# A change to a kernel

A Trainium2 kernel in Tile. Each change is traced through the code before it is run; then its result is given, and at the end why.

## The inputs

From the reference program:

~~~python
D_MODEL = 2048
BATCH = 1
SEQ = 512
DEPTH = 1
DN_HEADS = D_MODEL // 256
DN_HEAD_DIM = 128
DN_DIM = DN_HEADS * DN_HEAD_DIM
CONV_WIDTH = 4
CHUNK = 64
DF_HEADS = D_MODEL // 512
DF_HEAD_DIM = 128
DF_DIM = DF_HEADS * 2 * DF_HEAD_DIM
Q_BLOCK = 128
NUM_BUCKETS = 32
MAX_DISTANCE = 128
D_FF = 4 * D_MODEL
IN_COLS = 4 * DN_DIM + 2 * DN_HEADS + 3 * DF_DIM
MIX_WIDTH = DN_DIM + DF_DIM
kernel_name = "hybrid_gdn_diffattn_block"
_drawn_inputs = setup_inputs
def setup_inputs(seed: int = 0) -> dict:
    key = jax.random.key(seed)
    ks = jax.random.split(key, 20)
    f32 = jnp.float32
    nrm = lambda k, shape, s: jax.random.normal(k, shape, f32) * s
    x = jax.random.normal(ks[0], (BATCH, SEQ, D_MODEL), f32)
    attn_norm = 1.0 + nrm(ks[1], (DEPTH, D_MODEL), 0.02)
    w_in = nrm(ks[2], (DEPTH, D_MODEL, IN_COLS), D_MODEL ** -0.5)
    conv_w = nrm(ks[3], (DEPTH, CONV_WIDTH, 3 * DN_DIM), CONV_WIDTH ** -0.5)
    a_log = jnp.log(jax.random.uniform(ks[4], (DEPTH, DN_HEADS), f32, 1.0, 16.0))
    dt = jnp.exp(jax.random.uniform(ks[5], (DEPTH, DN_HEADS), f32, math.log(1e-3), math.log(1e-1)))
    dt_bias = dt + jnp.log(-jnp.expm1(-dt))
    dn_norm = 1.0 + nrm(ks[6], (DEPTH, DN_HEAD_DIM), 0.02)
    lambda_q1 = nrm(ks[7], (DEPTH, DF_HEAD_DIM), 0.1)
    lambda_k1 = nrm(ks[8], (DEPTH, DF_HEAD_DIM), 0.1)
    lambda_q2 = nrm(ks[9], (DEPTH, DF_HEAD_DIM), 0.1)
    lambda_k2 = nrm(ks[10], (DEPTH, DF_HEAD_DIM), 0.1)
    df_norm = 1.0 + nrm(ks[11], (DEPTH, 2 * DF_HEAD_DIM), 0.02)
    rel_bias = nrm(ks[12], (NUM_BUCKETS, DF_HEADS), 0.2)
    w_o = nrm(ks[13], (DEPTH, MIX_WIDTH, D_MODEL), MIX_WIDTH ** -0.5)
    mlp_norm = 1.0 + nrm(ks[14], (DEPTH, D_MODEL), 0.02)
    w_up = nrm(ks[15], (DEPTH, D_MODEL, D_FF), D_MODEL ** -0.5)
    w_down = nrm(ks[16], (DEPTH, D_FF, D_MODEL), D_FF ** -0.5)
    final_norm = 1.0 + nrm(ks[17], (D_MODEL,), 0.02)
    return {"x": x, "attn_norm": attn_norm, "w_in": w_in, "conv_w": conv_w,
            "a_log": a_log, "dt_bias": dt_bias, "dn_norm": dn_norm,
            "lambda_q1": lambda_q1, "lambda_k1": lambda_k1,
            "lambda_q2": lambda_q2, "lambda_k2": lambda_k2, "df_norm": df_norm,
            "rel_bias": rel_bias, "w_o": w_o, "mlp_norm": mlp_norm,
            "w_up": w_up, "w_down": w_down, "final_norm": final_norm}
def setup_inputs(seed=0):
    import zlib
    import numpy as np
    out = dict(_drawn_inputs(seed))
    spreads = {}
    factors = {'dn_norm': 7.644,
     'lambda_k1': 3.53,
     'lambda_q2': 3.444,
     'df_norm': 5.601,
     'mlp_norm': 3.393,
     'final_norm': 2.819}
    for name, (base, spread) in spreads.items():
        noise = np.random.default_rng([zlib.crc32(name.encode()), seed]).standard_normal(out[name].shape)
        drawn = base * np.exp(spread * noise) if base else spread * noise
        out[name] = __import__('jax').numpy.asarray(drawn.astype(out[name].dtype))
    for name, factor in factors.items():
        out[name] = (out[name] * factor).astype(out[name].dtype)
    return out
~~~

## The kernel

This version passes the check below. Parts that the changes do not touch are left out, as marked.

~~~python
import math
from contextlib import ExitStack, nullcontext
from itertools import chain
import numpy as np
import concourse.bass as bass
import concourse.tile as tile
from concourse import mybir
from concourse._compat import with_exitstack
from concourse.masks import make_identity
F32 = mybir.dt.float32
F32R = mybir.dt.float32r
AF = mybir.ActivationFunctionType
ALU = mybir.AluOpType
AX = mybir.AxisListType.X
P = 128
S = 512
NT = S // P
D = 2048
KD = D // P
NH = 8
NF = 4
DFF = 8192
NB = 32
NEG = -1.0e30
@with_exitstack
def hybrid_block(ctx: ExitStack, tc: tile.TileContext, x, attn_norm, w_in, conv_w, a_log, dt_bias,
                 dn_norm, lq1, lk1, lq2, lk2, df_norm, rel_bias, w_o, mlp_norm, w_up, w_down,
                 final_norm, onehot, out):
    nc = tc.nc
    V, A, G, T = nc.vector, nc.scalar, nc.gpsimd, nc.tensor
    cp = ctx.enter_context(tc.tile_pool(name="cp", bufs=1))
    mp = ctx.enter_context(tc.tile_pool(name="mp", bufs=1))
    bp = ctx.enter_context(tc.tile_pool(name="bp", bufs=1))
    dp = ctx.enter_context(tc.tile_pool(name="dp", bufs=1, space=bass.MemoryType.DRAM))
    ps = ctx.enter_context(tc.tile_pool(name="ps", bufs=1, space=bass.MemoryType.PSUM))
    BUFS = {"p": 10, "x": 2, "w": 8, "m": 2, "u": 16, "raw": 6, "hi": 3, "lo": 3}
    uid = [0]
    def big(tag, shape, dt=F32, nm=None):
        uid[0] += 1
        return bp.tile(shape, dt, tag=tag, bufs=BUFS[tag], name=f"{nm or tag}_{uid[0]}")
    def small(n, nm="sm", dt=F32):
        uid[0] += 1
        return mp.tile([P, n], dt, tag=f"small{n}", bufs=8, name=f"{nm}_{uid[0]}")
    def acc():
        uid[0] += 1
        return ps.tile([P, 512], F32, tag="acc", bufs=4, name=f"acc_{uid[0]}")
    def bank():
        uid[0] += 1
        return ps.tile([P, 512], F32, tag="s", bufs=4, name=f"s_{uid[0]}")
    sps = bank
    def flat(t):
        return t.rearrange("p c s -> p (c s)")
    def quad(t):
        return t.rearrange("p (c s) -> p c s", c=NT)
    xt = []
    for t in range(NT):
# ... lines 57 to 61 left out
        xt.append(row)
    def sumsq(src, col, on_act):
        junk = big("m", [P, 512], nm="junk")
        if on_act:
            return A.activation(junk, src, AF.Square, accum_out=col)
        else:
            return V.scalar_tensor_tensor(junk, src, 1.0, src, op0=ALU.mult, op1=ALU.mult, accum_out=col)
    xss = []
    floor = {}
# ... lines 71 to 74 left out
    ident = cp.tile([P, P], F32, name="ident")
    make_identity(nc, ident)
    ones = cp.tile([P, P], F32, name="ones")
    G.memset(ones, 1.0)
    upper = cp.tile([P, P], F32, name="upper")
    G.affine_select(upper, ones, [[1, P]], ALU.is_ge, 0.0, base=0, channel_multiplier=-1)
    slow = cp.tile([P, P], F32, name="slow")
    G.affine_select(slow, ones, [[-1, P]], ALU.is_gt, 0.0, base=0, channel_multiplier=1)
    flip = cp.tile([P, P], F32, name="flip")
    G.affine_select(flip, ones, [[1, P]], ALU.is_equal, 0.0, base=-(P - 1), channel_multiplier=1)
    mhalf = cp.tile([P, 16], F32, name="mhalf")
    G.memset(mhalf, -0.5)
    vrow = cp.tile([39, P], F32, name="vrow")
    for a, n, src in ((0, 16, attn_norm), (16, 16, mlp_norm), (32, 1, dn_norm), (33, 2, df_norm),
                      (35, 1, lq1), (36, 1, lk1), (37, 1, lq2), (38, 1, lk2)):
        A.dma_start(out=vrow[a:a + n, :], in_=src.rearrange("o (k p) -> (o k) p", p=P))
    crow = cp.tile([96, P], F32, name="crow")
    A.dma_start(out=crow, in_=conv_w[0].rearrange("j (k p) -> (j k) p", p=P))
    pv = sps()
    T.transpose(pv[:, 0:39], vrow, ident[:39, :39])
    vec = cp.tile([P, 39], F32, name="vec")
# ... lines 96 to 98 left out
    cw = cp.tile([P, 96], F32, name="cw")
    V.tensor_scalar(cw, pc[:, 0:96], 0.5, None, op0=ALU.mult)
    g_attn, g_mlp, g_dn = vec[:, 0:16], vec[:, 16:32], vec[:, 32:33]
    g_df = cp.tile([P, 2], F32, name="g_df")
    lam_init = 0.8 - 0.6 * math.exp(-0.3 * 0)
    V.tensor_scalar(g_df, vec[:, 33:35], 1.0 - lam_init, None, op0=ALU.mult)
    alb = cp.tile([P, 16], F32, name="alb")
    A.dma_start(out=alb[:, 0:8], in_=bass.AP(a_log.tensor, a_log.offset, [[0, P], [1, 8]]))
    A.dma_start(out=alb[:, 8:16], in_=bass.AP(dt_bias.tensor, dt_bias.offset, [[0, P], [1, 8]]))
    ea = cp.tile([P, 8], F32, name="ea")
    A.activation(ea, alb[:, 0:8], AF.Exp)
    lp = cp.tile([P, 2], F32, name="lp")
# ... lines 111 to 114 left out
    le = cp.tile([P, 2], F32, name="le")
    A.activation(le, plam[:, 0:2], AF.Exp)
    lam = cp.tile([P, 1], F32, name="lam")
    V.scalar_tensor_tensor(lam, le[:, 0:1], lam_init, le[:, 1:2], op0=ALU.add, op1=ALU.subtract)
    def behind(name):
        return tc.issue_after(floor[name].ins) if name in floor else nullcontext()
    def rsqrt(dst, src, n, scale, eps):
        t = small(n, "rs")
        r = V.tensor_scalar(t, src, scale, eps, op0=ALU.mult, op1=ALU.add)
        G.tensor_tensor(dst, t, mhalf[:, 0:n], op=ALU.pow)
        return r
    def load_w(src, shape, chain=True, tag="raw"):
        raw = big(tag, [P, int(np.prod(shape[1:]))])
        with tc.issue_after(last_load[0].ins) if last_load[0] else nullcontext():
            d = nc.sync.dma_start(out=raw.rearrange("p (k n) -> p k n", k=shape[1]), in_=src)
        if chain:
            last_load[0] = d
        return raw
    last_load = [None]
    def parts(raw, k, tags=("hi", "lo")):
        n = raw.shape[1]
        hi, lo = (big(t, [P, n], F32R) for t in tags)
        with behind("square"):
            A.activation(hi, raw, AF.Copy)
        with behind("mean"):
            floor["lo"] = V.tensor_sub(lo, raw, hi.bitcast(F32))
        return tuple(z.rearrange("p (k n) -> p k n", k=k) for z in (hi, lo))
    def split(src, shape, tags=("hi", "lo"), tag="raw"):
        return parts(load_w(src, shape, tag=tag), shape[1], tags)
    def split_rows(psrc, scale):
        u = big("u", [P, 2, 512], F32R)
        hi, lo = u[:, 0, :], u[:, 1, :]
        if scale is None:
            A.activation(hi, psrc, AF.Copy)
            V.tensor_sub(lo, psrc, hi.bitcast(F32))
        else:
            A.activation(hi, psrc, AF.Identity, scale=scale)
            V.scalar_tensor_tensor(lo, psrc, scale, hi.bitcast(F32), op0=ALU.mult, op1=ALU.subtract)
        return hi, lo
    def to_feature_major(rows, rstd, scales):
        r = []
        for q in range(4):
            rq = []
            for t in range(NT):
                if t % 2 == 0:
                    z = big("p" if q == 3 else "w", [P, 2, 512], nm="un")
                if t % 2:
                    with behind("square" if q else "sum"):
                        A.activation(z[:, t % 2, :], rows[t][q], AF.Copy, scale=rstd[t])
                else:
                    with behind("mean" if q else "add"):
                        V.tensor_scalar(z[:, t % 2, :], rows[t][q], rstd[t], None, op0=ALU.mult)
                rq.append(z[:, t % 2, :])
            for k in range(4 * q, 4 * q + 4):
                pt = bank()
                for t in range(NT):
                    T.transpose(pt[:, t * P:(t + 1) * P], rq[t][:, (k % 4) * P:(k % 4 + 1) * P], ident)
                r.append(split_rows(pt, scales[:, k:k + 1]))
        return r
    def rms_cols(ss, n, eps):
        tot = small(n, "tot")
        V.tensor_reduce(tot, ss.rearrange("p (n q) -> p n q", n=n), axis=AX, op=ALU.add)
        rs = small(n, "rstd")
        floor["last mean"] = rsqrt(rs, tot, n, 1.0 / D, eps)
        return rs
    def cols_steps(po, w, col, act, parts_=1, tag="raw"):
        for u in range(2):
            hi, lo = split(w[u * 1024:(u + 1) * 1024, col:col + P].rearrange("(k p) n -> p k n", p=P), [P, 8, P], tag=tag)
            for j in range(8):
                k = u * 8 + j
                ah, al = act[k]
                T.matmul(po, lhsT=hi[:, j, :], rhs=ah, start=k == 0, stop=False)
                T.matmul(po, lhsT=hi[:, j, :], rhs=al, start=False, stop=False)
                T.matmul(po, lhsT=lo[:, j, :], rhs=ah, start=False, stop=k == KD - 1)
                if (j + 1) % (8 // parts_) == 0:
                    yield
    def rows_steps(po, w, col, n, act, ks=range(KD), by_token=0, done=None, ready=()):
        per = max(j for j in range(1, 1024 // n + 1) if len(ks) % j == 0)
        held = []
        def three(t, k, bh, bl):
            ah, al = act(k) if callable(act) else act[k]
            o = po[t][:, 0:n]
            st = slice(t * P, (t + 1) * P)
            T.matmul(o, lhsT=ah[:, st], rhs=bh, start=k == 0, stop=False)
            T.matmul(o, lhsT=ah[:, st], rhs=bl, start=False, stop=False)
            T.matmul(o, lhsT=al[:, st], rhs=bh, start=False, stop=k == KD - 1)
        for u in range(0, len(ks), per):
            r0 = ks[u] * P
            if callable(act):
                act(ks[u])
            if u // per < len(ready):
                hi, lo = ready[u // per]
            else:
                hi, lo = split(w[r0:r0 + per * P, col:col + n].rearrange("(k p) n -> p k n", p=P), [P, per, n])
            for j in range(per):
                k = ks[u + j]
                if u + j >= len(ks) - by_token:
                    held.append((k, hi[:, j, :], lo[:, j, :]))
                    continue
                for t in range(NT):
                    three(t, k, hi[:, j, :], lo[:, j, :])
                yield
        if held:
            for t in range(NT):
                for k, bh, bl in held:
                    three(t, k, bh, bl)
                done(t)
                yield
    def run(g, n=None):
        for i, _ in enumerate(g):
            if n is not None and i + 1 >= n:
                return
    def weave(steps, *streams):
        for _ in steps:
            for g in streams:
                next(g, None)
    def staggered(*streams):
        live, step = list(streams), 0
        while live:
            for e in list(live):
                if step >= e[0] and next(e[1], live) is live:
                    live.remove(e)
            step += 1
            yield
    W = w_in[0]
    C_Z, C_DQ, C_DK, C_DV = 3072, 4112, 5136, 6160
    first_z = [split(W[u * 256:(u + 1) * 256, C_Z:C_Z + 384].rearrange("(k p) n -> p k n", p=P), [P, 2, 384]) for u in range(2)]
    uT = to_feature_major(xt, [rms_cols(ss, 1, 1e-6) for ss in xss], g_attn)
    floor.clear()
    szscr = [dp.tile([P, 1024], F32, name=f"szscr_{i}") for i in range(NH // 2)]
    yscr = [dp.tile([P, 1024], F32, name=f"yscr_{i}") for i in range(KD // 2)]
    sz = [big("w", [P, 2, NT, P], nm="sz") for _ in range(4)]
    ab = cp.tile([P, NT, 16], F32, name="ab")
    for lo_h, nh in ((0, 3), (3, 3), (6, 2)):
        n = nh * P + (16 if lo_h == 6 else 0)
        po = [bank() if lo_h == 3 else acc() for _ in range(NT)]
# ... lines 251 to 262 left out
    NS = NH * NT
    beta = cp.tile([P, NH, NT], F32, name="beta")
    gg = cp.tile([P, NH, NT], F32, name="gg")
    bv = ab[:, :, 0:8].rearrange("p t h -> p h t")
    av = ab[:, :, 8:16].rearrange("p t h -> p h t")
    def s32(nm):
        uid[0] += 1
        return mp.tile([P, NH, NT], F32, tag="s32", bufs=6, name=f"{nm}_{uid[0]}")
    e1 = s32("e1")
    A.activation(e1, bv, AF.Exp, scale=-1.0)
    V.tensor_scalar(e1, e1, 1.0, None, op0=ALU.add)
    V.reciprocal(beta, e1)
    xa = s32("xa")
# ... lines 276 to 278 left out
    A.activation(ex, ex, AF.Exp, scale=-1.0)
    dd = s32("dd")
    V.tensor_scalar(dd, ex, 2.0, None, op0=ALU.add)
    V.reciprocal(dd, dd)
    V.tensor_mul(ex, ex, dd)
    s2 = s32("s2")
# ... lines 285 to 289 left out
    V.scalar_tensor_tensor(dd, ex, 2.0, dd, op0=ALU.mult, op1=ALU.mult)
    V.tensor_scalar(xa, xa, 0.0, None, op0=ALU.max)
# ... lines 292 to 294 left out
    dec = cp.tile([P, 3, NH, NT], F32, name="dec")
    gc = cp.tile([P, NS], F32, name="gc")
    gcscr = dp.tile([NS, P], F32, name="gcscr")
# ... lines 298 to 305 left out
    gcT = cp.tile([NS, P], F32, name="gcT")
    V.tensor_copy(gcT, pg[0:NS, 0:P])
    nc.sync.dma_start(out=gcscr, in_=gcT)
    rb = cp.tile([P, NF], F32, name="rb")
    G.memset(rb, 0.0)
    G.memset(rb[32:33, :], NEG)
    A.dma_start(out=rb[0:NB, :], in_=rel_bias)
    oh = big("m", [P, 383], nm="oh")
    A.dma_start(out=oh, in_=onehot)
# ... lines 315 to 318 left out
    rscr = dp.tile([NF, 383], F32, name="rscr")
    A.dma_start(out=rscr, in_=rrow)
    def conv_silu(po, tile_i, dst):
        z = big("x", [P, 2, 512], nm="cv")
        c, th = z[:, 0, :], z[:, 1, :]
        A.activation(c, po, AF.Identity, scale=cw[:, 72 + tile_i:73 + tile_i])
        for sft in (1, 2, 3):
            j = 3 - sft
            V.scalar_tensor_tensor(c[:, sft:], po[:, 0:512 - sft], cw[:, 24 * j + tile_i:24 * j + tile_i + 1],
                                   c[:, sft:], op0=ALU.mult, op1=ALU.add)
        A.activation(th, c, AF.Tanh)
        V.scalar_tensor_tensor(dst, quad(th), 1.0, quad(c), op0=ALU.add, op1=ALU.mult)
    def bc(col, n=P):
        return col.unsqueeze(2).to_broadcast([P, NT, n])
    def b4(nm, tag="w"):
        return big(tag, [P, 8, P], nm=nm)
    def half(i):
        return slice(4 * i, 4 * i + 4)
    def delta_proj(b, st):
        st.update(b=b, heads=(2 * b, 2 * b + 1), kq=[])
        for i, hd in enumerate(st["heads"]):
            for a, off in ((0, 1024), (1, 0), (2, 2048)):
                po = acc()
                yield from cols_steps(po, W, off + hd * P, uT, 2)
                if a == 0:
                    st["kq"].append(b4("kq", "p").rearrange("p (c a) s -> p c a s", a=2))
                if a == 2 and i == 0:
                    st["vT"] = b4("vT", "p")
                dst = st["vT"][:, half(i), :] if a == 2 else st["kq"][i][:, :, a, :]
                conv_silu(po, (8, 0, 16)[a] + hd, dst)
    def delta_tail(st):
# ... lines 350 to 403 left out
        mscr = dp.tile([8, 4, 32, 32], F32, name=f"mscr_{h0}")
        tscr = dp.tile([8, 4, 32, 32], F32, name=f"tscr_{h0}")
        for b in range(4):
            nc.sync.dma_start(out=mscr[:, b].rearrange("c r s -> r c s"), in_=dm[32 * b:32 * b + 32, :, 32 * b:32 * b + 32])
        L = big("m", [P, 1024], nm="L")
# ... lines 409 to 413 left out
        X = work[:, 0, :].rearrange("p (r s) -> p r s", r=8)
# ... lines 415 to 425 left out
        st.update(dm=dm, pT=pT, kdec=kdec, tscr=tscr, nbe=nbe, qn=qn)
        yield
    def delta_scan(st):
# ... lines 429 to 433 left out
        for _ in range(4):
# ... lines 435 to 437 left out
        R = b4("R")
        yield
        R = b4("R")
# ... lines 441 to 462 left out
        t1, R2 = t0, R
# ... lines 464 to 530 left out
        fac = small(8, "fac")
# ... lines 532 to 550 left out
    def attn_cols(hd, st):
        for a, c0 in (("k", C_DK), ("q", C_DQ)):
            for m in range(2):
                po = acc()
                yield from cols_steps(po, W, c0 + (2 * hd + m) * P, uT, 2)
                if m == 0:
                    st[a] = big("p", [P, 2, 512], nm="d" + a)
                A.activation(st[a][:, m, :], po, AF.Copy, scale=1.0 if a == "k" else P ** -0.5)
    def attn_values(pair, vt):
        po = [acc() for _ in range(NT)]
        yield from rows_steps(po, W, C_DV + pair * 512, 512, uT)
        for t in range(NT):
            if t % 2 == 0:
                vh = big("p", [P, 2, 512], F32R, nm="dvh")
                vl = big("p" if pair else "x", [P, 2, 512], F32R, nm="dvl")
            hi, lo = vh[:, t % 2, :], vl[:, t % 2, :]
            A.activation(hi, po[t], AF.Copy)
            V.tensor_sub(lo, po[t], hi.bitcast(F32))
            vt.append((hi, lo))
    def attention(hd, st, vt, keep=None):
        voff = hd % 2 * 256
        qT, kT = st["q"], st["k"]
        on = big("w", [P, NT, 256], nm="on")
# ... lines 574 to 600 left out
        def weights(i):
            nk = (i + 1) * P
            pt = sps()
            for kb in range(i + 1):
                T.transpose(pt[:, kb * P:(kb + 1) * P], blk[i]["e"][:, 0, kb * P:(kb + 1) * P], ident)
            z = big("w", [P, 2, 512], F32R, nm="at")
            A.activation(z[:, 0, 0:nk], pt[:, 0:nk], AF.Copy)
            V.tensor_sub(z[:, 1, 0:nk], pt[:, 0:nk], z[:, 0, 0:nk].bitcast(F32))
            blk[i]["z"] = z
# ... lines 610 to 646 left out
    def rel_bias_tiles():
        hank = big("m", [P, 2, 512], nm="hank")
        with tc.issue_after(last_load[0].ins):
            nc.sync.dma_start(out=hank.rearrange("p i (a b) -> p (i a) b", a=2),
                              in_=bass.AP(rscr.tensor, rscr.offset, [[1, P], [383, NF], [1, 256]]))
        bias = big("p", [P, NF, 256], nm="bias")
        for i in range(2):
            pb = bank()
            T.matmul(pb, lhsT=flip, rhs=hank[:, i, :], start=True, stop=True)
            V.tensor_copy(bias[:, 2 * i:2 * i + 2, :].rearrange("p a b -> p (a b)"), pb)
        return bias
# ... lines 658 to 672 left out
    def half_tile():
        return big("p", [P, 2, 2, 256], nm="hf")
    def two(src):
        z = big("w", [P, 2, 2, 256], F32R, nm="op")
        A.activation(z[:, 0], src, AF.Copy)
        V.tensor_sub(z[:, 1], src, z[:, 0].bitcast(F32))
        return z[:, 0], z[:, 1]
    def seven_steps(left, f):
        a11, a21, a12, a22 = left[0][:, 0], left[0][:, 1], left[1][:, 0], left[1][:, 1]
        f["a12"] = two(a12)
        yield
        f["a11"] = two(a11)
        z = big("m", [P, 2, 2, 256], nm="s12")
        s1, s2 = z[:, 0], z[:, 1]
        V.tensor_add(s1, a21, a22)
        yield
        f["s1"] = two(s1)
        V.tensor_sub(s2, s1, a11)
        yield
        f["s2"] = two(s2)
        s4 = s1
        V.tensor_sub(s4, a12, s2)
        yield
        f["s4"] = two(s4)
        s3 = s2
        V.tensor_sub(s3, a11, a21)
        yield
        f["s3"] = two(s3)
        yield
        f["a22"] = two(a22)
        yield
    def product(bank, fac, wts, first, last_):
        (ah, al), (bh, bl) = fac, wts
        for k in range(2):
            for t in range(2):
                st = slice(t * P, (t + 1) * P)
                T.matmul(bank[t], lhsT=ah[:, k, st], rhs=bh[:, k, :], start=first and k == 0, stop=False, skip_group_check=True)
                T.matmul(bank[t], lhsT=ah[:, k, st], rhs=bl[:, k, :], start=False, stop=False, skip_group_check=True)
                T.matmul(bank[t], lhsT=al[:, k, st], rhs=bh[:, k, :], start=False, stop=last_ and k == 1, skip_group_check=True)
    def block_steps(f, w, row0, rows):
        for p in range(2):
            def quarter(i, j):
                r0, c0 = row0 + 256 * i, 1024 * j + 512 * p
                return load_w(w[r0:r0 + 256, c0:c0 + 512].rearrange("(k p) n -> p k n", p=P), [P, 2, 512])
            def add(bank, half, cg, op=ALU.add):
                for t in range(2):
                    dst = rows[2 * half + t][cg]
                    if op == ALU.add:
                        V.tensor_add(dst, bank[t], dst)
                    else:
                        V.tensor_sub(dst, dst, bank[t])
            b21, b11, b12, b22 = quarter(1, 0), quarter(0, 0), quarter(0, 1), quarter(1, 1)
            Y = [bank(), bank()]
            product(Y, f["a12"], parts(b21, 2), True, True)
            add(Y, 0, p)
            yield
            X = [acc(), acc()]
            product(X, f["a11"], parts(b11, 2), True, False)
            add(X, 0, p)
            yield
            t1 = b11
            V.tensor_sub(t1, b12, b11)
            Z = [acc(), acc()]
            product(Z, f["s1"], parts(t1, 2), True, False)
            add(Z, 1, p + 2)
            yield
            t2 = t1
            V.tensor_sub(t2, b22, t1)
            product(X, f["s2"], parts(t2, 2), False, False)
            add(X, 0, p + 2)
            yield
            product(Z, f["s4"], parts(b22, 2), False, True)
            add(Z, 0, p + 2)
            yield
            t3 = b12
            V.tensor_sub(t3, b22, b12)
            product(X, f["s3"], parts(t3, 2), False, True)
            add(X, 1, p)
            add(X, 1, p + 2)
            yield
            t4 = b21
            V.tensor_sub(t4, t2, b21)
            Y = [bank(), bank()]
            product(Y, f["a22"], parts(t4, 2), True, True)
            add(Y, 1, p, ALU.subtract)
            yield
    mixT = {}
    def mix(k):
        if k not in mixT:
            k0 = k - k % 2
            if k0 == KD - 2:
                yt = last_y[0]
            else:
                yt = load_w(yscr[k0 // 2].rearrange("p (k n) -> p k n", k=2), [P, 2, 512]).rearrange("p (k n) -> p k n", k=2)
            for i in range(2):
                mixT[k0 + i] = split_rows(yt[:, i, :], None)
        return mixT[k]
    h = [[None] * 4 for _ in range(NT)]
    ss = small(16, "ss")
    def residual(cgp, po):
        xr = [load_w(x[0, 2 * i * P:2 * (i + 1) * P, cgp * 512:(cgp + 1) * 512].rearrange("(t p) n -> p t n", p=P), [P, 2, 512])
              for i in range(2)]
        def one(t):
            if cgp % 2 == 0:
                z = big("p", [P, 2, 512], nm="h")
                h[t][cgp], h[t][cgp + 1] = z[:, 0, :], z[:, 1, :]
            floor["last add"] = V.tensor_add(h[t][cgp], po[t], xr[t // 2][:, (t % 2) * 512:(t % 2 + 1) * 512])
            floor["last square"] = sumsq(h[t][cgp], ss[:, 4 * t + cgp:4 * t + cgp + 1], True)
        return one
    po = [[acc() for _ in range(NT)]]
    weave(rows_steps(po[0], w_o[0], 0, 512, mix, range(KD - 2)), att)
    run(att)
    po.append([bank() for _ in range(NT)])
    run(rows_steps(po[1], w_o[0], 512, 512, mix, range(KD - 2)))
    for c in range(2):
        run(rows_steps(po[c], w_o[0], c * 512, 512, mix, range(KD - 2, KD)))
        one = residual(c, po[c])
        for t in range(NT):
            one(t)
    po = [acc() for _ in range(NT)]
    run(rows_steps(po, w_o[0], 2 * 512, 512, mix))
    one = residual(2, po)
    for t in range(NT):
        one(t)
    po = [bank() for _ in range(NT)]
    one = residual(3, po)
    rstd = []
    def finish(t):
        one(t)
        rstd.append(rms_cols(ss[:, 4 * t:4 * t + 4], 1, 1e-6))
    run(rows_steps(po, w_o[0], 3 * 512, 512, mix, by_token=4, done=finish))
    def up_unit(u):
        return split(w_up[0, u * 256:(u + 1) * 256, 0:512].rearrange("(k p) n -> p k n", p=P), [P, 2, 512])
    first = up_unit(0)
    floor.update({n: floor["last " + n] for n in ("add", "square", "mean")}, sum=floor["last square"])
    uT = to_feature_major(h, rstd, g_mlp)
    NBLK = DFF // 512
    def up_steps(b, j, left):
        z = half_tile()
        for k in range(2):
            po = sps()
            yield from cols_steps(po, w_up[0], (4 * b + 2 * j + k) * P, uT, tag="x")
            squared_relu(z, k, po)
        left.append(z)
    def squared_relu(z, k, po):
        r = big("m", [P, 512], nm="relu")
        A.activation(r, po, AF.Relu)
        A.activation(z[:, :, k, :], r.rearrange("p (i s) -> p i s", i=2), AF.Square)
    def up_first():
        po = [acc() for _ in range(4)]
        for u in range(KD // 2):
            hi, lo = up_unit(u) if u else first
            for j in range(2):
                k = 2 * u + j
                ah, al = uT[k]
                for c in range(4):
                    st = slice(c * P, (c + 1) * P)
                    T.matmul(po[c], lhsT=hi[:, j, st], rhs=ah, start=k == 0, stop=False)
                    T.matmul(po[c], lhsT=hi[:, j, st], rhs=al, start=False, stop=False)
                    T.matmul(po[c], lhsT=lo[:, j, st], rhs=ah, start=False, stop=k == KD - 1)
        for j in range(2):
            z = half_tile()
            for k in range(2):
                squared_relu(z, k, po[2 * j + k])
            lefts[0].append(z)
    def up(b, j):
        return up_steps(b, j, lefts[b]) if b < NBLK else iter(())
    lefts = [[] for _ in range(NBLK)]
    facs = [{} for _ in range(NBLK)]
    up_first()
    floor.clear()
    run(seven_steps(lefts[0], facs[0]))
    run(up(1, 0))
    for b in range(NBLK - 2):
        down = block_steps(facs[b], w_down[0], 512 * b, h)
        for p in range(2):
            ups = up(b + 1, 1) if p == 0 else up(b + 2, 0)
            fac = seven_steps(lefts[b + 1], facs[b + 1]) if p == 1 else iter(())
            for i in range(7):
                next(down)
                next(fac, None)
                if i % 2 == 0:
                    next(ups, None)
            run(ups)
    down = block_steps(facs[NBLK - 2], w_down[0], 512 * (NBLK - 2), h)
    ups = up(NBLK - 1, 1)
    for i in range(7):
        next(down)
        if i % 2 == 0:
            next(ups, None)
    run(ups)
    lft = lefts[NBLK - 1]
    fac = [[two(lft[j][:, i]) for i in range(2)] for j in range(2)]
    wts = {}
    def plain_steps(t):
        for cg in range(4):
            po = bank()
            for j in range(2):
                if (cg, j) not in wts:
                    r0 = 512 * (NBLK - 1) + 256 * j
                    wts[cg, j] = split(w_down[0, r0:r0 + 256, cg * 512:(cg + 1) * 512].rearrange("(k p) n -> p k n", p=P),
                                       [P, 2, 512], ("u", "u"))
                bh, bl = wts[cg, j]
                ah, al = fac[j][t // 2]
                st = slice((t % 2) * P, (t % 2 + 1) * P)
                for k in range(2):
                    T.matmul(po, lhsT=ah[:, k, st], rhs=bh[:, k, :], start=j == 0 and k == 0, stop=False)
                    T.matmul(po, lhsT=ah[:, k, st], rhs=bl[:, k, :], start=False, stop=False)
                    T.matmul(po, lhsT=al[:, k, st], rhs=bh[:, k, :], start=False, stop=j == 1 and k == 1)
            V.tensor_add(h[t][cg], po, h[t][cg])
            yield
    steps = [plain_steps(t) for t in range(NT)]
    for i in range(7):
        next(down)
        next(steps[0 if i < 4 else 1], None)
    for _ in down:
        pass
    gfin = []
    for i in range(2):
        z = big("raw", [P, 2, 512], nm="gfin")
        with tc.issue_after(last_load[0].ins):
            nc.sync.dma_start(out=flat(z), in_=bass.AP(final_norm.tensor, final_norm.offset + i * 1024, [[0, P], [1, 1024]]))
        gfin += [z[:, 0, :], z[:, 1, :]]
    for t in range(NT):
# ... lines 897 to 903 left out
        for q in range(4):
# ... lines 905 to 908 left out
            else:
                A.activation(h[t][q], h[t][q], AF.Copy, scale=rs)
            nc.sync.dma_start(out=out[0, t * P:(t + 1) * P, q * 512:(q + 1) * 512], in_=h[t][q])
def _onehot():
    import math as m
    oh = np.zeros((128, 383), np.float32)
    for t in range(383):
        rel = 255 - t
        if rel < 0:
            oh[32, t] = 1.0
            continue
        b = rel if rel < 16 else min(31, 16 + int(m.log(rel / 16) / m.log(8) * 16))
        oh[b, t] += 1.0
        oh[31, t] -= 1.0
    return oh
_INS = ['x', 'attn_norm', 'w_in', 'conv_w', 'a_log', 'dt_bias', 'dn_norm', 'lambda_q1', 'lambda_k1',
        'lambda_q2', 'lambda_k2', 'df_norm', 'rel_bias', 'w_o', 'mlp_norm', 'w_up', 'w_down', 'final_norm']
def kernel(**inputs):
    import concourse.bacc as bacc
    from concourse.bass_utils import run_bass_kernel_spmd
    nc = bacc.Bacc("TRN2", target_bir_lowering=False, num_devices=1)
    arrays, args = {}, []
    for name in _INS + ["onehot"]:
        a = _onehot() if name == "onehot" else np.ascontiguousarray(inputs[name])
        arrays[f"in_{name}_dram"] = a
        args.append(nc.dram_tensor(f"in_{name}_dram", a.shape, mybir.dt.from_np(a.dtype), kind="ExternalInput").ap())
    args.append(nc.dram_tensor("out_0_dram", (1, S, D), F32, kind="ExternalOutput").ap())
    with tile.TileContext(nc) as tc:
        hybrid_block(tc, *args)
    r = run_bass_kernel_spmd(nc, [arrays], core_ids=[0])
    return r.results[0]["out_0_dram"]
~~~

## The check

Each version is built for the chip and then run in the instruction-level simulator with its race detector on. The run must end, and the outputs must be finite and agree with the reference within bounds. A version can fail by a data race, a semaphore race, a deadlock, NaN or inf, wrong values, a read of memory that it has not written, or a refusal by the build. The simulator fills memory that was never written with NaN and refuses most reads of bytes that still belong to an earlier tile. Tile gives a tile its slot at its first write; tiles of one tag take their slots in the order in which the code first writes them, while other ready work may be reordered; a deadlock over slots is found when the kernel is built.

## Change 1, to the kernel above

~~~diff
--- before.py
+++ after.py
@@ -33,7 +33,7 @@
     bp = ctx.enter_context(tc.tile_pool(name="bp", bufs=1))
     dp = ctx.enter_context(tc.tile_pool(name="dp", bufs=1, space=bass.MemoryType.DRAM))
     ps = ctx.enter_context(tc.tile_pool(name="ps", bufs=1, space=bass.MemoryType.PSUM))
-    BUFS = {"p": 10, "x": 2, "w": 8, "m": 2, "u": 16, "raw": 6, "hi": 3, "lo": 3}
+    BUFS = {"p": 10, "x": 2, "w": 8, "m": 2, "u": 16, "raw": 9, "hi": 3, "lo": 3}
     uid = [0]
     def big(tag, shape, dt=F32, nm=None):
         uid[0] += 1
@@ -670,92 +670,120 @@
     att = staggered((0, scan), (9, attention(0, df[0], dv[0])), (21, attention(1, df[1], dv[0])),
                     (33, attention(2, df[2], dv[1])), (48, attention(3, df[3], dv[1], last_y)))
     weave(chain(attn_values(1, dv[1]), attn_cols(2, df[2]), attn_cols(3, df[3])), att)
-    def half_tile():
-        return big("p", [P, 2, 2, 256], nm="hf")
-    def two(src):
-        z = big("w", [P, 2, 2, 256], F32R, nm="op")
+    def pair_of(src, tag):
+        z = big(tag, [P, 2, 2, 256], F32R, nm="op")
         A.activation(z[:, 0], src, AF.Copy)
         V.tensor_sub(z[:, 1], src, z[:, 0].bitcast(F32))
-        return z[:, 0], z[:, 1]
-    def seven_steps(left, f):
+        return z
+    fscr = {}
+    def keep(b, name, src):
+        z = pair_of(src, "w")
+        fscr[b, name] = dp.tile([P, 1024], F32, name=f"f_{name}_{b}")
+        nc.sync.dma_start(out=fscr[b, name], in_=z.bitcast(F32).rearrange("p a k s -> p (a k s)"))
+    FACTORS = ("a11", "s1", "s2", "s4", "s3", "a12", "a22")
+    def seven_steps(b, left):
         a11, a21, a12, a22 = left[0][:, 0], left[0][:, 1], left[1][:, 0], left[1][:, 1]
-        f["a12"] = two(a12)
-        yield
-        f["a11"] = two(a11)
         z = big("m", [P, 2, 2, 256], nm="s12")
         s1, s2 = z[:, 0], z[:, 1]
-        V.tensor_add(s1, a21, a22)
-        yield
-        f["s1"] = two(s1)
-        V.tensor_sub(s2, s1, a11)
-        yield
-        f["s2"] = two(s2)
-        s4 = s1
-        V.tensor_sub(s4, a12, s2)
-        yield
-        f["s4"] = two(s4)
-        s3 = s2
-        V.tensor_sub(s3, a11, a21)
-        yield
-        f["s3"] = two(s3)
-        yield
-        f["a22"] = two(a22)
-        yield
-    def product(bank, fac, wts, first, last_):
-        (ah, al), (bh, bl) = fac, wts
-        for k in range(2):
+        G.tensor_add(s1, a21, a22)
+        keep(b, "a11", a11)
+        yield
+        G.tensor_sub(s2, s1, a11)
+        keep(b, "s1", s1)
+        yield
+        keep(b, "s2", s2)
+        yield
+        G.tensor_sub(s1, a12, s2)
+        keep(b, "a12", a12)
+        yield
+        keep(b, "s4", s1)
+        yield
+        G.tensor_sub(s2, a11, a21)
+        keep(b, "a22", a22)
+        yield
+        keep(b, "s3", s2)
+        yield
+    def four_steps(b, left):
+        for j in range(2):
+            for i in range(2):
+                keep(b, f"a{i + 1}{j + 1}", left[j][:, i])
+                yield
+    def recall(b, name):
+        z = big("w" if name in ("a12", "a22") else "u", [P, 2, 2, 256], F32R, nm="fac")
+        with tc.issue_after(last_load[0].ins):
+            last_load[0] = nc.sync.dma_start(out=z.bitcast(F32).rearrange("p a k s -> p (a k s)"), in_=fscr[b, name])
+        return z[:, 0], z[:, 1]
+    def product(bank, facs, wts, first, last_):
+        for n, ((ah, al), raw) in enumerate(zip(facs, wts)):
+            bh, bl = parts(raw, 2)
+            for k in range(2):
+                for t in range(2):
+                    st = slice(t * P, (t + 1) * P)
+                    head, tail = first and n == 0 and k == 0, last_ and n == len(facs) - 1 and k == 1
+                    T.matmul(bank[t], lhsT=ah[:, k, st], rhs=bh[:, k, :], start=head, stop=False, skip_group_check=True)
+                    T.matmul(bank[t], lhsT=ah[:, k, st], rhs=bl[:, k, :], start=False, stop=False, skip_group_check=True)
+                    T.matmul(bank[t], lhsT=al[:, k, st], rhs=bh[:, k, :], start=False, stop=tail, skip_group_check=True)
+    def block_steps(bs, f, p, w, rows):
+        def quarter(i, j):
+            c0 = 1024 * j + 512 * p
+            return [load_w(w[512 * b + 256 * i:512 * b + 256 * i + 256, c0:c0 + 512].rearrange("(k p) n -> p k n", p=P), [P, 2, 512])
+                    for b in bs]
+        def factor(name):
+            if name not in f:
+                f[name] = [recall(b, name) for b in bs]
+            return f[name]
+        def add(bank, half, cg, op=ALU.add):
             for t in range(2):
-                st = slice(t * P, (t + 1) * P)
-                T.matmul(bank[t], lhsT=ah[:, k, st], rhs=bh[:, k, :], start=first and k == 0, stop=False, skip_group_check=True)
-                T.matmul(bank[t], lhsT=ah[:, k, st], rhs=bl[:, k, :], start=False, stop=False, skip_group_check=True)
-                T.matmul(bank[t], lhsT=al[:, k, st], rhs=bh[:, k, :], start=False, stop=last_ and k == 1, skip_group_check=True)
-    def block_steps(f, w, row0, rows):
-        for p in range(2):
-            def quarter(i, j):
-                r0, c0 = row0 + 256 * i, 1024 * j + 512 * p
-                return load_w(w[r0:r0 + 256, c0:c0 + 512].rearrange("(k p) n -> p k n", p=P), [P, 2, 512])
-            def add(bank, half, cg, op=ALU.add):
-                for t in range(2):
-                    dst = rows[2 * half + t][cg]
-                    if op == ALU.add:
-                        V.tensor_add(dst, bank[t], dst)
-                    else:
-                        V.tensor_sub(dst, dst, bank[t])
-            b21, b11, b12, b22 = quarter(1, 0), quarter(0, 0), quarter(0, 1), quarter(1, 1)
-            Y = [bank(), bank()]
-            product(Y, f["a12"], parts(b21, 2), True, True)
-            add(Y, 0, p)
-            yield
-            X = [acc(), acc()]
-            product(X, f["a11"], parts(b11, 2), True, False)
-            add(X, 0, p)
-            yield
-            t1 = b11
-            V.tensor_sub(t1, b12, b11)
-            Z = [acc(), acc()]
-            product(Z, f["s1"], parts(t1, 2), True, False)
-            add(Z, 1, p + 2)
-            yield
-            t2 = t1
-            V.tensor_sub(t2, b22, t1)
-            product(X, f["s2"], parts(t2, 2), False, False)
-            add(X, 0, p + 2)
-            yield
-            product(Z, f["s4"], parts(b22, 2), False, True)
-            add(Z, 0, p + 2)
-            yield
-            t3 = b12
-            V.tensor_sub(t3, b22, b12)
-            product(X, f["s3"], parts(t3, 2), False, True)
-            add(X, 1, p)
-            add(X, 1, p + 2)
-            yield
-            t4 = b21
-            V.tensor_sub(t4, t2, b21)
-            Y = [bank(), bank()]
-            product(Y, f["a22"], parts(t4, 2), True, True)
-            add(Y, 1, p, ALU.subtract)
-            yield
+                dst = rows[2 * half + t][cg]
+                if op == ALU.add:
+                    V.tensor_add(dst, bank[t], dst)
+                else:
+                    V.tensor_sub(dst, dst, bank[t])
+        def diff(E, out, a, b):
+            for o, x1, x2 in zip(out, a, b):
+                E.tensor_sub(o, x1, x2)
+        fa = factor("a11")
+        b11 = quarter(0, 0)
+        X = [acc(), acc()]
+        product(X, fa, b11, True, False)
+        add(X, 0, p)
+        yield
+        fa = factor("s1")
+        b12 = quarter(0, 1)
+        t1 = b11
+        diff(V, t1, b12, b11)
+        Z = [acc(), acc()]
+        product(Z, fa, t1, True, False)
+        add(Z, 1, p + 2)
+        yield
+        fa = factor("s2")
+        b22 = quarter(1, 1)
+        t2 = t1
+        diff(V, t2, b22, t1)
+        product(X, fa, t2, False, False)
+        add(X, 0, p + 2)
+        yield
+        product(Z, factor("s4"), b22, False, True)
+        add(Z, 0, p + 2)
+        yield
+        t3 = b12
+        diff(G, t3, b22, b12)
+        product(X, factor("s3"), t3, False, True)
+        add(X, 1, p)
+        add(X, 1, p + 2)
+        yield
+        fa = factor("a12")
+        b21 = quarter(1, 0)
+        Y = [bank(), bank()]
+        product(Y, fa, b21, True, True)
+        add(Y, 0, p)
+        yield
+        t4 = b21
+        diff(G, t4, t2, b21)
+        Y = [bank(), bank()]
+        product(Y, factor("a22"), t4, True, True)
+        add(Y, 1, p, ALU.subtract)
+        yield
     mixT = {}
     def mix(k):
         if k not in mixT:
@@ -801,77 +829,206 @@
         one(t)
         rstd.append(rms_cols(ss[:, 4 * t:4 * t + 4], 1, 1e-6))
     run(rows_steps(po, w_o[0], 3 * 512, 512, mix, by_token=4, done=finish))
+    NBLK = DFF // 512
     def up_unit(u):
         return split(w_up[0, u * 256:(u + 1) * 256, 0:512].rearrange("(k p) n -> p k n", p=P), [P, 2, 512])
     first = up_unit(0)
     floor.update({n: floor["last " + n] for n in ("add", "square", "mean")}, sum=floor["last square"])
-    uT = to_feature_major(h, rstd, g_mlp)
-    NBLK = DFF // 512
-    def up_steps(b, j, left):
-        z = half_tile()
-        for k in range(2):
-            po = sps()
-            yield from cols_steps(po, w_up[0], (4 * b + 2 * j + k) * P, uT, tag="x")
-            squared_relu(z, k, po)
-        left.append(z)
-    def squared_relu(z, k, po):
-        r = big("m", [P, 512], nm="relu")
-        A.activation(r, po, AF.Relu)
-        A.activation(z[:, :, k, :], r.rearrange("p (i s) -> p i s", i=2), AF.Square)
+    hscr = [dp.tile([P, 2, 512], F32, name=f"hscr_{i}") for i in range(8)]
+    uh, uf = [], [[], []]
+    for q in range(4):
+        rq = []
+        for t in range(NT):
+            if t % 2 == 0:
+                z = big("w", [P, 2, 512], nm="un")
+            if t % 2:
+                with behind("square" if q else "sum"):
+                    A.activation(z[:, t % 2, :], h[t][q], AF.Copy, scale=rstd[t])
+            else:
+                with behind("mean" if q else "add"):
+                    V.tensor_scalar(z[:, t % 2, :], h[t][q], rstd[t], None, op0=ALU.mult)
+            rq.append(z[:, t % 2, :])
+        for k in range(4 * q, 4 * q + 4):
+            pt = bank()
+            for t in range(NT):
+                T.transpose(pt[:, t * P:(t + 1) * P], rq[t][:, (k % 4) * P:(k % 4 + 1) * P], ident)
+            z = big("u", [P, 2, 2, 256], F32R, nm="uh")
+            pv, sc = pt.rearrange("p (i s) -> p i s", i=2), g_mlp[:, k:k + 1]
+            A.activation(z[:, :, 0, :], pv, AF.Identity, scale=sc)
+            V.scalar_tensor_tensor(z[:, :, 1, :], pv, sc, z[:, :, 0, :].bitcast(F32), op0=ALU.mult, op1=ALU.subtract)
+            uh.append(z)
+    for cg in range(4):
+        for t in range(NT):
+            nc.sync.dma_start(out=hscr[2 * cg + t // 2][:, t % 2, :], in_=h[t][cg])
+    for k in range(KD):
+        if k % 2 == 0:
+            uf[k // 8].append(big("w", [P, 2, 2, 256], nm="uf"))
+        G.tensor_tensor(uf[k // 8][k % 8 // 2][:, k % 2], uh[k][:, :, 0, :].bitcast(F32), uh[k][:, :, 1, :].bitcast(F32), op=ALU.add)
+    def half_tile():
+        return big("w", [P, 2, 2, 256], nm="hf")
     def up_first():
         po = [acc() for _ in range(4)]
         for u in range(KD // 2):
             hi, lo = up_unit(u) if u else first
             for j in range(2):
                 k = 2 * u + j
-                ah, al = uT[k]
+                ah, al = uh[k][:, :, 0, :], uh[k][:, :, 1, :]
                 for c in range(4):
                     st = slice(c * P, (c + 1) * P)
                     T.matmul(po[c], lhsT=hi[:, j, st], rhs=ah, start=k == 0, stop=False)
                     T.matmul(po[c], lhsT=hi[:, j, st], rhs=al, start=False, stop=False)
                     T.matmul(po[c], lhsT=lo[:, j, st], rhs=ah, start=False, stop=k == KD - 1)
+        left = []
         for j in range(2):
             z = half_tile()
             for k in range(2):
-                squared_relu(z, k, po[2 * j + k])
-            lefts[0].append(z)
-    def up(b, j):
-        return up_steps(b, j, lefts[b]) if b < NBLK else iter(())
-    lefts = [[] for _ in range(NBLK)]
-    facs = [{} for _ in range(NBLK)]
-    up_first()
+                r = big("m", [P, 512], nm="relu")
+                A.activation(r, po[2 * j + k], AF.Relu)
+                A.activation(z[:, :, k, :], r.rearrange("p (i s) -> p i s", i=2), AF.Square)
+            left.append(z)
+        return left
+    fu = {n: [None] * 8 for n in ("a11", "a12", "a22", "s1", "s2", "s3", "s4")}
+    def u_factors():
+        for q in range(4):
+            xa, xb = uf[0][q], uf[1][q]
+            a11, a21, a12, a22 = xa[:, :, 0, :], xa[:, :, 1, :], xb[:, :, 0, :], xb[:, :, 1, :]
+            z = big("m", [P, 2, 2, 256], nm="s12")
+            s1, s2 = z[:, 0], z[:, 1]
+            def put(n, src, tag):
+                o = big(tag, [P, 2, 2, 256], F32R, nm="u" + n)
+                A.activation(o[:, :, 0, :], src, AF.Copy)
+                V.tensor_sub(o[:, :, 1, :], src, o[:, :, 0, :].bitcast(F32))
+                for i in range(2):
+                    fu[n][2 * q + i] = o[:, i]
+            V.tensor_add(s1, a21, a22)
+            put("s1", s1, "p")
+            V.tensor_sub(s2, s1, a11)
+            put("s2", s2, "p")
+            V.tensor_sub(s1, a12, s2)
+            put("s4", s1, "x" if q < 2 else "p")
+            V.tensor_sub(a21, a11, a21)
+            for i in range(2):
+                k = 2 * q + i
+                fu["a11"][k], fu["a12"][k], fu["a22"][k] = uh[k][:, 0], uh[8 + k][:, 0], uh[8 + k][:, 1]
+                o = uh[k][:, 1]
+                A.activation(o[:, 0, :], a21[:, i, :], AF.Copy)
+                V.tensor_sub(o[:, 1, :], a21[:, i, :], o[:, 0, :].bitcast(F32))
+                fu["s3"][k] = o
+            yield
+    def up_product(bank, name, wts, first, last_):
+        for n, raw in enumerate(wts):
+            bh, bl = parts(raw, 4)
+            for j in range(4):
+                k = 4 * n + j
+                ah, al = fu[name][k][:, 0, :], fu[name][k][:, 1, :]
+                for c in range(2):
+                    dst, st = bank[:, c * 256:(c + 1) * 256], slice(c * P, (c + 1) * P)
+                    head, tail = first and k == 0 and c == 0, last_ and k == 7
+                    T.matmul(dst, lhsT=bh[:, j, st], rhs=ah, start=head, stop=False, skip_group_check=True)
+                    T.matmul(dst, lhsT=bh[:, j, st], rhs=al, start=False, stop=False, skip_group_check=True)
+                    T.matmul(dst, lhsT=bl[:, j, st], rhs=ah, start=False, stop=tail, skip_group_check=True)
+    def up_steps(b, left):
+        def quarter(i, j):
+            c0 = 512 * b + 256 * j
+            return [load_w(w_up[0, 1024 * i + 512 * n:1024 * i + 512 * n + 512, c0:c0 + 256].rearrange("(k p) n -> p k n", p=P), [P, 4, 256])
+                    for n in range(2)]
+        def diff(out, a, b):
+            for o, x1, x2 in zip(out, a, b):
+                V.tensor_sub(o, x1, x2)
+        def squared_relu(dst):
+            A.activation(dst, dst, AF.Relu)
+            A.activation(dst, dst, AF.Square)
+        flat2 = lambda z: z.rearrange("p k s -> p (k s)")
+        left += [half_tile(), half_tile()]
+        c11, c21, c12, c22 = (flat2(left[j][:, i]) for j in range(2) for i in range(2))
+        e1, e2 = (big("w", [P, 2, 512], nm="e") for _ in range(2))
+        x1, p5, u2, u3 = e1[:, 0, :], e1[:, 1, :], e2[:, 0, :], e2[:, 1, :]
+        b11 = quarter(0, 0)
+        bA = acc()
+        up_product(bA, "a11", b11, True, False)
+        A.activation(x1, bA, AF.Copy)
+        yield
+        b12 = quarter(0, 1)
+        t1 = b11
+        diff(t1, b12, b11)
+        bC = acc()
+        up_product(bC, "s1", t1, True, False)
+        A.activation(p5, bC, AF.Copy)
+        yield
+        b22 = quarter(1, 1)
+        t2 = t1
+        diff(t2, b22, t1)
+        bB = bank()
+        up_product(bB, "s2", t2, True, False)
+        V.tensor_add(u2, bB, x1)
+        yield
+        b21 = quarter(1, 0)
+        up_product(bA, "a12", b21, False, True)
+        A.activation(c11, bA, AF.Relu)
+        A.activation(c11, c11, AF.Square)
+        yield
+        t4 = b21
+        diff(t4, t2, b21)
+        bD = bank()
+        up_product(bD, "a22", t4, True, True)
+        yield
+        up_product(bC, "s4", b22, False, True)
+        V.tensor_add(c12, bC, u2)
+        squared_relu(c12)
+        yield
+        t3 = b12
+        diff(t3, b22, b12)
+        up_product(bB, "s3", t3, False, True)
+        V.tensor_add(u3, bB, x1)
+        V.tensor_sub(c21, u3, bD)
+        squared_relu(c21)
+        G.tensor_add(c22, u3, p5)
+        squared_relu(c22)
+        yield
+    left = up_first()
     floor.clear()
-    run(seven_steps(lefts[0], facs[0]))
-    run(up(1, 0))
-    for b in range(NBLK - 2):
-        down = block_steps(facs[b], w_down[0], 512 * b, h)
+    run(u_factors())
+    for b in range(1, NBLK):
+        fac, nxt = seven_steps(b - 1, left), []
+        for _ in up_steps(b, nxt):
+            next(fac, None)
+        run(fac)
+        left = nxt
+    last_fac = four_steps(NBLK - 1, left)
+    hb = []
+    for i in range(8):
+        z = big("p", [P, 2, 512], nm="hb")
+        hb.append(z)
+    h = [[hb[2 * cg + t // 2][:, t % 2, :] for cg in range(4)] for t in range(NT)]
+    def rows_back(cgs):
+        for cg in cgs:
+            for i in range(2):
+                with tc.issue_after(last_load[0].ins):
+                    last_load[0] = nc.sync.dma_start(out=hb[2 * cg + i], in_=hscr[2 * cg + i])
+    groups = [[b, b + 1] for b in range(0, NBLK - 2, 2)] + [[NBLK - 2]]
+    for g in groups:
+        f = {}
         for p in range(2):
-            ups = up(b + 1, 1) if p == 0 else up(b + 2, 0)
-            fac = seven_steps(lefts[b + 1], facs[b + 1]) if p == 1 else iter(())
-            for i in range(7):
+            down = block_steps(g, f, p, w_down[0], h)
+            if g is groups[0]:
                 next(down)
-                next(fac, None)
-                if i % 2 == 0:
-                    next(ups, None)
-            run(ups)
-    down = block_steps(facs[NBLK - 2], w_down[0], 512 * (NBLK - 2), h)
-    ups = up(NBLK - 1, 1)
-    for i in range(7):
-        next(down)
-        if i % 2 == 0:
-            next(ups, None)
-    run(ups)
-    lft = lefts[NBLK - 1]
-    fac = [[two(lft[j][:, i]) for i in range(2)] for j in range(2)]
+                rows_back((p, p + 2))
+            if g is groups[-1] and p == 1:
+                break
+            for _ in down:
+                next(last_fac, None)
+    fac = []
     wts = {}
     def plain_steps(t):
         for cg in range(4):
-            po = bank()
+            po = acc() if cg % 2 else bank()
             for j in range(2):
                 if (cg, j) not in wts:
+                    if not fac:
+                        fac.extend([[recall(NBLK - 1, f"a{i + 1}{j + 1}") for i in range(2)] for j in range(2)])
                     r0 = 512 * (NBLK - 1) + 256 * j
                     wts[cg, j] = split(w_down[0, r0:r0 + 256, cg * 512:(cg + 1) * 512].rearrange("(k p) n -> p k n", p=P),
-                                       [P, 2, 512], ("u", "u"))
+                                       [P, 2, 512], ("x", "x") if cg == 3 and j else ("u", "u"))
                 bh, bl = wts[cg, j]
                 ah, al = fac[j][t // 2]
                 st = slice((t % 2) * P, (t % 2 + 1) * P)
@@ -926,7 +1083,7 @@
 def kernel(**inputs):
     import concourse.bacc as bacc
     from concourse.bass_utils import run_bass_kernel_spmd
-    nc = bacc.Bacc("TRN2", target_bir_lowering=False, num_devices=1)
+    nc = bacc.Bacc("TRN2", target_bir_lowering=False, num_devices=1, dynamic_dma_scratch_size=1024)
     arrays, args = {}, []
     for name in _INS + ["onehot"]:
         a = _onehot() if name == "onehot" else np.ascontiguousarray(inputs[name])
~~~

### Trace

1. The hunks, in order.
- `BUFS["raw"]` goes from 6 to 9.
- `two`, the old `seven_steps`, `product` and `block_steps` become `pair_of`, `keep` (DRAM scratch `fscr`), `four_steps`, `recall`, and versions that work on pairs of blocks. `add` touches `rows`.
- `to_feature_major(h, ...)` is inlined: 16 `uh` tiles in "u", 8 `uf` tiles in "w", and `hscr` in DRAM.
- `half_tile` moves from "p" to "w". `up_first` returns `left`.
- `u_factors` uses "m", "p" and "x". `up_steps` works on the seven products, with PSUM tags "acc" and "s".
- The main loop is split into an up phase and a down phase. `hb` is 8 "p" tiles, filled by `rows_back`.
- `plain_steps` alternates banks and takes its factors from `recall`.
- `dynamic_dma_scratch_size=1024` is set.

2. Space. Each "raw" tile is at most 1024 fp32, which is 4096 bytes. Three more add 12288 bytes. The Trainium skill's SBUF page gives 16 KiB per partition to the DMA-descriptor scratch. If the argument counts bytes per partition, 16384 - 1024 = 15360 bytes come free, more than 12288. The tagged tiles sum to 40+8+32+8+64+36+12+12 = 212 KiB. The old 200 KiB left at most 8 KiB for `cp` and `mp` under 208, so the new total is at most 220 of 223 KiB. The space closes.

3. Engine legality. `G.tensor_add`, `G.tensor_sub` and `G.tensor_tensor` take SBUF tiles only: `s1`, `a21`, the `raw` quarters, `uh`, `u3`, `p5`. No GpSimd operand is in PSUM. `hf`, `uf` and the factor tiles are all [P, 1024] and fit their slots.

4. PSUM groups in `up_product`. `head` is true only for k == 0 and c == 0, so the first matmul clears the bits of the whole bank. Columns 256:512 then find their bits clear and overwrite. `bA` runs a11 with `first` True, then a12 with `first` False, so it adds. `bC` and `bB` follow the same pattern. Per block the tags take two "acc" and two "s" tiles out of four each. This is sound.

5. The `uh` tiles. "u" has 16 slots and k runs 0..15, so all are held through `up_first`. In `u_factors`, `o = uh[k][:, 1]` is overwritten only for k < 8, after `up_first` has traced its reads of `uh[k][:, :, 0, :]`. Tile orders that write behind those reads, and `uf` has already been formed. `fu["a22"]` uses `uh[8 + k][:, 1]`, which stays intact.

6. The "p" tag. `h` holds 8 tiles until its stores to `hscr` finish, and those stores are traced before the factors. `u_factors` then wants s1: 4, s2: 4, s4 for q = 2, 3: 2, which is 10 of 10. The "x" tag gets s4 for q = 0, 1, which is 2 of 2. `half_tile` no longer takes "p", so this count closes. `hb` needs 8 after the up phase ends.

7. The "w" tag around `up_first`. The `un` tiles are temporary: 2 per q, last read by the transposes. Then `if k % 2 == 0: uf[k // 8].append(big("w", ...))` runs for k = 0, 2, ..., 14 and makes 8 tiles. "w" has 8 slots. Is any `uf` tile free before the next "w" tile? Their only readers are `xa, xb = uf[0][q], uf[1][q]` in `u_factors`. The next "w" tiles in code order are the two from `half_tile()` in `up_first`. The code has `left = up_first()` before `run(u_factors())`.

8. Could `u_factors` be scheduled ahead, since other ready work may be reordered? Its trip q = 0 starts with `z = big("m", ..., nm="s12")` and `V.tensor_add(s1, a21, a22)`, the first write of an "m" tile. "m" has 2 slots. In code order the four `relu` tiles of `up_first` come before it on the same tag.
- `r0`: `A.activation(r, po[0], AF.Relu)` takes m slot 0. Its reader is the Square into `z[:, :, 0, :]`, the first write of `hf` 0, which needs a "w" slot.
- `r1`: takes m slot 1. Its Square also writes `hf` 0.
- `r2`: needs a slot of `r0` or `r1`, and neither is released before its Square has run.
- `s12` for q = 0 must follow `r2` and `r3`, so it gets no slot.

9. Closing the circle. `hf` 0 waits for a release of some `uf` tile. For q = 0 that release needs the reads in `u_factors`: `V.tensor_add(s1, a21, a22)`, the `s2` and `s4` subtractions, `V.tensor_sub(a21, a11, a21)`, and the copies of `a21` into `uh`. All stand behind the write of `s12`. `s12` waits for `r2` and `r3`, `r2` waits for the Square of `r0`, and that Square waits for `hf` 0. Trips q = 1..3 also begin with an "m" tile, later still. Nothing outside the circle frees a "w" or an "m" slot, because `sz`, `on`, `at` and `un` precede `uf`, and no `uf` tile lacks a reader. Before the change `half_tile` drew from "p", with 10 slots against 8 `h` tiles, so two were left and the Square could run. The cycle does not depend on timing.

10. The down phase. `next(down)` on the first group runs to the first yield, which includes `add(X, 0, p)`: `V.tensor_add(dst, bank[t], dst)` on `rows[0][0]`, which is `hb[0][:, 0, :]`. Only afterwards does `rows_back((p, p + 2))` load `hb[0]`. So `hb[0]` is read before any write, and the later load would also erase that sum. For p = 1 the same happens with `hb[2]`. This is a second certain fault, which appears as a read of unwritten or foreign bytes once the program runs.

11. Other places. The groups are [0,1], ..., [12,13], [14], and block 15 goes through `plain_steps`. `four_steps` needs 4 yields and the group loops offer many more, so `fscr[15, ...]` is written before `recall`. The last group breaks at p = 1 with a fresh `down`, whose seven steps the tail then consumes. In `block_steps`, "raw" holds at most b11, b12, b22, b21 in pairs, 8 of 9.

12. Weighing. Two faults are certain: the slot cycle among "w" and "m" around `up_first` and `u_factors`, and the read of `hb` ahead of `rows_back`. The slot cycle is found while slots are assigned in the build, before the simulator can see the early read. The forecast is a deadlock over slots, with the early read of `hb` as the alternative should the cycle not bite.

Verdict before the run: it deadlocks (chance of passing: 3 in 100).

### Result

The version deadlocked.

~~~text
DeadlockException: Deadlock detected!
Tile raw_1451_9004 (needed by I-9005, InstDMACopy from kernel.py::129) is waiting for a slot of tag 'raw' of pool 'bp' (bufs=9); all of that tag's slots are held by raw_1398_8523, raw_1399_8525, raw_1407_8592, raw_1408_8594, raw_1415_8662, raw_1416_8664, raw_1423_8731, raw_1424_8733, raw_1450_9002.
Tile hf_1372_8433 (needed by I-8436, InstActivation from kernel.py::887) is waiting for a slot of tag 'w' of pool 'bp' (bufs=8); all of that tag's slots are held by uf_1339_8171, uf_1340_8174, uf_1341_8177, uf_1342_8180, uf_1343_8183, uf_1344_8186, uf_1345_8189, uf_1346_8192.
Tile relu_1376_8441 (needed by I-8442, InstActivation from kernel.py::886) is waiting for a slot of tag 'm' of pool 'bp' (bufs=2); all of that tag's slots are held by relu_1373_8434, relu_1374_8437.
Tile hi_1420_8697 (needed by I-8699, InstActivation from kernel.py::138) is waiting for a slot of tag 'hi' of pool 'bp' (bufs=3); all of that tag's slots are held by hi_1410_8599, hi_1412_8627, hi_1418_8669.
If the tiles on a line above must be live at the same time, raise bufs= for their tag or give some of them another tag.
  line 1093, in kernel: with tile.TileContext(nc) as tc:
~~~

## Trying a fix

Steps 7 to 9 found it: hf_1372 waits behind uf_1339 to uf_1346 on "w", relu_1376 behind relu_1373 and relu_1374 on "m". The raw_1451 and hi_1420 lines are later work backing up. Step 10's early read of `hb` is mended too.

~~~diff
--- before.py
+++ after.py
@@ -678,5 +678,5 @@
     fscr = {}
     def keep(b, name, src):
-        z = pair_of(src, "w")
+        z = pair_of(src, "w" if b else "p")
         fscr[b, name] = dp.tile([P, 1024], F32, name=f"f_{name}_{b}")
         nc.sync.dma_start(out=fscr[b, name], in_=z.bitcast(F32).rearrange("p a k s -> p (a k s)"))
@@ -881,5 +881,5 @@
         left = []
         for j in range(2):
-            z = half_tile()
+            z = big("p", [P, 2, 2, 256], nm="hf")
             for k in range(2):
                 r = big("m", [P, 512], nm="relu")
@@ -988,7 +988,8 @@
     left = up_first()
     floor.clear()
+    run(seven_steps(0, left))
     run(u_factors())
     for b in range(1, NBLK):
-        fac, nxt = seven_steps(b - 1, left), []
+        fac, nxt = seven_steps(b - 1, left) if b > 1 else iter(()), []
         for _ in up_steps(b, nxt):
             next(fac, None)
@@ -1012,5 +1013,4 @@
             down = block_steps(g, f, p, w_down[0], h)
             if g is groups[0]:
-                next(down)
                 rows_back((p, p + 2))
             if g is groups[-1] and p == 1:
~~~

Block 0's two `hf` tiles take the two "p" slots that `h` leaves. Its factors use "p" slots freed by the `hscr` stores and finish before `u_factors` wants all ten, so no "w" tile stands between `uf` and its readers. `hb` is loaded before its first add. No tag grows. What remains uncertain is the unexercised down phase: the space total, the F32R scratch round trip, and the 16 "u" slots at the tail. Chance of passing: 77 in 100.

The patched version passed the check.

The run passes, so the slot cycle is gone and the space total and the `fscr` round trip hold in the check; the patched version was not run on a chip. The patch cures the fault. It gives up the overlap of block 0's `seven_steps` with `up_steps` of block 1, and the load of `hb` behind the first `next(down)`. A separate tag for the two `hf` tiles is another place, if space allows. No run tested the `rows_back` hunk alone.

## Why change 1 failed

The deciding rule comes from the description of the check: tiles of one tag are first written in code order, so ready work cannot take a slot ahead of an earlier tile of its tag. Before the change, `half_tile` drew from "p" and no `uf` tiles existed.

For `hb` the rule is that an add that reads its destination needs that destination written earlier in code order. In the original kernel the `h` tiles stayed in "p" and were never reloaded.

On a chip. The build stops while the instructions are being ordered, so no program exists and nothing reaches a chip.

The trace in hindsight. The forecast was right. Step 7 decided it by counting the "w" slots against readers behind `left = up_first()`, and step 8 closed the escape by reordering through "m". The deciding steps 7 to 9 hold. The message says nothing about the space question of step 2; the pass of the patched version, which enlarges no tag, bears out that the space closes. Step 9's claim that earlier "w" tiles are gone touched left-out attention lines; the list of slot holders confirms it. The second fault, in step 10, never ran, because the build stopped first. The patched version lacks it: that `next(down)` is deleted.

To carry over. When a tile moves to another tag, list that tag's live holders at its first write and find where their last readers stand in code order. Then check whether those readers wait for the moved tile, directly or through a slot of another tag whose holders wait for it.
